# Two-layer transformer trunk with adaptive modulation and two gated attention branches

A Trainium2 kernel in Tile, and a series of changes to it. Each change is traced through the code, then its result is given.

The kernel keeps the normalised activations feature-major as a high part `uh` and a low part `ul`, and multiplies them on the tensor engine with weights that are split in the same way. `Stream` loads raw weight halves into five `raw` slots, and each `tick` splits a given number of quarter chunks into the two-slot `wh` and `wl` rings, or into `G` tiles for keys in `in_slots`. `weave` interleaves the mixers with the projection chunks, and `later` defers small jobs by a count of ticks. `out_proj` applies the output weights and gate and updates the residual, and `layer_norm` schedules `make_u`, which fills `uh` and `ul` for the next layer. Tile dependencies order reads after writes, and a ring slot passes on when the last access to its earlier tile is done.

## The inputs

The reference program's inputs, by name, type and shape:

~~~text
x: float32 [1, 512, 1024]
c: float32 [1, 1024]
rel_table: float32 [32, 24]
ln_g: float32 [2, 1024]
ln_b: float32 [2, 1024]
w_ada: float32 [2, 1024, 3072]
b_ada: float32 [2, 3072]
w_in: float32 [2, 1024, 8448]
b_gate: float32 [2, 2048]
q_norm_g: float32 [2, 64]
k_norm_g: float32 [2, 64]
w_pa: float32 [2, 512, 1024]
w_pb: float32 [2, 512, 1024]
w_o: float32 [2, 1024, 1024]
~~~

## The kernel

This version passes the check below. Parts that the changes do not touch are left out, as marked.

~~~python
from collections import deque
from contextlib import ExitStack
import numpy as np
import concourse.bass as bass
import concourse.tile as tile
from concourse import mybir
from concourse._compat import with_exitstack
from concourse.masks import make_identity
F32 = mybir.dt.float32
F32R = mybir.dt.float32r
AF = mybir.ActivationFunctionType
OP = mybir.AluOpType
AX = mybir.AxisListType
S, D, DEPTH = 512, 1024, 2
NIN = 8448
AQ, AK, AV, AZ = 0, 1536, 3072, 4608
BQ, BK, BZ, GL = 5120, 5632, 5888, 6400
ALPHA = float((2 * DEPTH) ** 0.25)
NEG = -1e30
NG = 40
RATE = 1.1
WARM = (6, 6)
APART = (1, 2)
PIECES = (1, 1, 1, 1, 2, 2, 2, 2, 1, 1, 1, 1, 0, 0, 1, 1)
FIRST = (2, 1, 1, 1, 1, 0, 1, 1)
LN = (3, 4)
_STAT = {}
@with_exitstack
def trunk_kernel(ctx, tc, x, c, rel_table, ln_g, ln_b, w_ada, b_ada, w_in, b_gate,
                 q_norm_g, k_norm_g, w_pa, w_pb, w_o, rope, buckets, out):
    nc = tc.nc
    pe, act, dve, pool, sp = nc.tensor, nc.scalar, nc.vector, nc.gpsimd, nc.sync
    def dram(t, off, ap):
        return bass.AP(tensor=t.tensor, offset=t.offset + off, ap=ap)
    one = ctx.enter_context(tc.tile_pool(name="one", bufs=1))
    ring = ctx.enter_context(tc.tile_pool(name="ring", bufs=2))
    psum = ctx.enter_context(tc.tile_pool(name="psum", bufs=1, space=bass.MemoryType.PSUM))
    dsc = ctx.enter_context(tc.tile_pool(name="dsc", bufs=1, space=bass.MemoryType.DRAM))
    ctx.enter_context(tc.manual_schedule())
    MUL, ADD, SUB = OP.mult, OP.add, OP.subtract
    uid = [0]
    def fresh(p):
        uid[0] += 1
        return f"{p}{uid[0]}"
    class Slots:
        def __init__(self, pool_, tag, n, shape):
            self.pool, self.tag, self.shape = pool_, tag, shape
            self.free_ = deque(range(n))
            self.slot = {}
            self.low = n
        def get(self, dt=F32, shape=None):
            i = self.free_.popleft()
            self.low = min(self.low, len(self.free_))
            n = fresh(self.tag)
            t = self.pool.tile(shape or self.shape, dt, tag=f"{self.tag}_{i}", name=n)
            self.slot[id(t)] = (i, t)
            return t
        def put(self, *ts):
            for t in ts:
                i, _ = self.slot.pop(id(t))
                self.free_.append(i)
    G = Slots(one, "g", NG, [128, 512])
    B1 = Slots(psum, "b", 4, [128, 512])
    def big(tag):
        return psum.tile([128, 1024], F32, tag=tag, name=fresh(tag))
    def tmp4(tag="s"):
        return ring.tile([128, 1024], F32, tag=tag, name=fresh(tag))
    def mm(o, l, r, start, stop):
        pe.matmul(o, l, r, start=start, stop=stop, skip_group_check=True)
    class Stream:
        RAW = 5
        def __init__(self):
            self.loads, self.jobs, self.ready = deque(), deque(), deque()
            self.out = 0
            self.raws = {}
        def add(self, key, raws):
            for k, r in enumerate(raws):
                self.loads.append((key, k, r))
        def prefetch(self):
            while self.loads and self.out < self.RAW:
                key, k, aps = self.loads.popleft()
                t = ring.tile([128, 4, 256], F32, tag="raw", bufs=self.RAW, name=fresh("raw"))
                for dst, src in aps:
                    sp.dma_start(t[:, dst[0]:dst[1], dst[2]:dst[3]], src)
                self.raws[key, k] = t
                self.out += 1
        def taken(self, key, k):
            del self.raws[key, k]
            self.out -= 1
    W = Stream()
    def chunk_aps(mat, n, c0):
        def half(k0):
            return [((0, 4, 0, 256), dram(mat, k0 * 128 * n + c0, [[n, 128], [128 * n, 4], [1, 256]]))]
        return half
    def w_chunk(key, mat, n, c0):
        h = chunk_aps(mat, n, c0)
        return key, [h(0), h(4)]
    def ada_piece(l, cols, k0):
        aps = []
        for s, c0 in enumerate(cols):
            aps.append(((0, 4, s * 128, s * 128 + 128),
                        dram(w_ada[l], k0 * 128 * 3 * D + c0, [[3 * D, 128], [128 * 3 * D, 4], [1, 128]])))
        return aps
    ada_cols = {}
    for g in range(8):
        ada_cols[g] = (g * 128, D + g * 128)
    for g in range(4):
        ada_cols[8 + g] = (2 * D + g * 256, 2 * D + g * 256 + 128)
    hi_lo = {}
    class Held:
        def __init__(self):
            self.tiles = [G.get(F32R, [128, 2, 256]) for _ in range(4)]
        def __getitem__(self, ix):
            k = ix[1]
            if isinstance(k, slice):
                return self.tiles[k.start // 2][:]
            return self.tiles[k // 2][(ix[0], k % 2) + ix[2:]]
    in_slots = {(l, "wo3") for l in range(DEPTH)} | {(l, "bq1") for l in range(1, DEPTH)}
    def drop(key):
        for w in hi_lo.pop(key):
            if isinstance(w, Held):
                G.put(*w.tiles)
    def split_piece(key, p):
        if p == 0:
            if key in in_slots:
                hi, lo = Held(), Held()
            else:
                hi = ring.tile([128, 8, 256], F32R, tag="wh", name=fresh("wh"))
                lo = ring.tile([128, 8, 256], F32R, tag="wl", name=fresh("wl"))
            hi_lo[key] = (hi, lo)
        hi, lo = hi_lo[key]
        raw = W.raws[key, p // 2]
        s, d = slice(2 * (p % 2), 2 * (p % 2) + 2), slice(2 * p, 2 * p + 2)
        act.activation(hi[:, d], raw[:, s], AF.Copy)
# ... lines 135 to 138 left out
    for l in range(DEPTH):
        wl = w_in[l]
        cs = [("bkv", BK), ("bq0", BQ), ("bq1", BQ + 256)]
        for hf in range(2):
            for g in (1, 2, 0):
                cs += [(f"{n}{g}{hf}", b + g * 512 + hf * 256) for n, b in (("v", AV), ("q", AQ), ("k", AK))]
        cs += [("bz0", BZ), ("bz1", BZ + 256), ("az0", AZ), ("az1", AZ + 256)]
        ch = [w_chunk((l, n), wl, NIN, c0) for n, c0 in cs]
        for j in range(4):
            ch.append(w_chunk((l, f"gb{j}"), wl, NIN, GL + D + 256 * j))
            ch.append(w_chunk((l, f"ga{j}"), wl, NIN, GL + 256 * j))
            ch.append(((l, f"pab{j}"), [chunk_aps(m[l], D, 256 * j)(0) for m in (w_pa, w_pb)]))
        for j in range(4):
            ch.append(w_chunk((l, f"wo{j}"), w_o[l], D, 256 * j))
        order.append(ch)
    seq = [k for ch in order for k, _ in ch]
    seq = seq[3:]
    ada_at = {}
    for i in range(24):
        ada_at.setdefault((0, 3 + i), []).append((0, 8 + i // 2, i % 2) if i < 8 else (1, (i - 8) // 2, i % 2))
    for i in range(8):
        ada_at.setdefault((1, 3 + i), []).append((1, 8 + i // 2, i % 2))
    for l in range(DEPTH):
        for i, (k, r) in enumerate(order[l]):
            if l or i >= 3:
                W.add(k, r)
            for (al, g, h) in ada_at.get((l, i), []):
                W.add(("ada", al, g), [None] * 0)
                W.loads.append((("ada", al, g), h, ada_piece(al, ada_cols[g], 4 * h)))
    idn = one.tile([128, 128], F32, name="idn")
    make_identity(nc, idn)
    ones = one.tile([128, 128], F32, name="ones")
    dve.memset(ones, 1.0)
    mhalf = one.tile([128, 1], F32, name="mhalf")
    dve.memset(mhalf, -0.5)
    cols = one.tile([128, 128], F32, name="cols")
    sc = one.tile([128, 8], F32, name="sc")
# ... lines 176 to 178 left out
    aff = one.tile([128, 16], F32, name="aff")
    crow = one.tile([8, 128], F32, name="crow")
    sp.dma_start(crow, dram(c, 0, [[128, 8], [1, 128]]))
    row_src = []
    for l in range(DEPTH):
        row_src += [(8 + 40 * l, 24, b_ada[l]), (32 + 40 * l, 16, b_gate[l])]
    row_src += [(88, 8, ln_g[0]), (96, 8, ln_b[0])]
    def row_load(rows, i):
        at, n, src = row_src[i]
        sp.dma_start(rows[at:at + n, 0:128], dram(src, 0, [[128, n], [1, 128]]))
    def start_constants():
        rows = G.get()
        pool.memset(rows[:, 0:128], 0.0)
        row_load(rows, 0)
        bank = B1.get()
        pe.transpose(bank[:, 0:8], crow, idn[0:8, 0:8])
        act.activation(sc, bank[:, 0:8], AF.Sigmoid)
        dve.tensor_mul(sc, sc, bank[:, 0:8])
        B1.put(bank)
        return rows
    def bias_rows(rows, part):
        s = slice(0, 32) if part == 0 else slice(32, 128)
        bank = B1.get()
        pe.transpose(bank[:, :128], rows[:, 0:128], idn)
        dve.tensor_copy(cols[:, s], bank[:, s])
        B1.put(bank)
        b = bcol[part]
        dve.tensor_scalar(b[:, 8:16], b[:, 8:16], 1.0, None, op0=ADD)
        if part:
            G.put(rows)
    def affine(l):
        dve.tensor_mul(aff[:, 8:16], lncol[0], mod[l][:, 8:16])
        dve.tensor_mul(aff[:, 0:8], lncol[1], mod[l][:, 8:16])
        dve.tensor_add(aff[:, 0:8], aff[:, 0:8], mod[l][:, 0:8])
    arow = dsc.tile([16, 128], F32, name="arow")
    def affine_rows(l):
        affine(l)
        def f():
            b = B1.get()
            pe.transpose(b[0:16, 0:128], aff, idn)
            t = small.tile([16, 128], F32, tag="fr", name=fresh("fr"))
            dve.tensor_copy(t, b[0:16, 0:128])
            B1.put(b)
            sp.dma_start(arow, t)
        later(1, f)
    mod = [one.tile([128, 16], F32, name=f"mod{l}") for l in range(DEPTH)]
    gate = {}
    accs = {}
    def acc_tile():
        return ring.tile([128, 256], F32, tag="acc", bufs=4, name=fresh("acc"))
    def ada_pool(raw, h):
        a = acc_tile()
        pool.tensor_tensor(out=raw, in0=raw, in1=sc[:, 4 * h:4 * h + 4, None].to_broadcast([128, 4, 256]), op=MUL)
        pool.tensor_tensor(out=raw[:, 0:2], in0=raw[:, 0:2], in1=raw[:, 2:4], op=ADD)
        pool.tensor_tensor(out=a, in0=raw[:, 0], in1=raw[:, 1], op=ADD)
        return a
    def ada_dve(a, raw, h, k, first):
        col = sc[:, 4 * h + k:4 * h + k + 1]
        if first:
            dve.tensor_scalar(a, raw[:, k], col, None, op0=MUL)
        else:
            dve.scalar_tensor_tensor(a, raw[:, k], col, a, op0=MUL, op1=ADD)
    def ada_step(key, h, raw):
        _, l, g = key
        a = ada_pool(raw, h)
        if h == 0:
            accs[key] = a
        else:
            b = accs.pop(key)
            pool.tensor_tensor(out=a, in0=a, in1=b, op=ADD)
            later(4, lambda: ada_sum(l, g, [a]))
    def ada_sum(l, g, a2):
        b = B1.get()
        for i, a in enumerate(a2):
            if g < 8:
                for j in range(2):
                    mm(b[:, j:j + 1], a[:, 128 * j:128 * j + 128], ones[:, 0:1], i == 0 and j == 0, a is a2[-1])
            else:
                mm(b[:, 0:256], ones, a, i == 0, a is a2[-1])
        if g < 8:
            dve.tensor_add(mod[l][:, g::8], b[:, 0:2], bcol[l][:, g::8])
        else:
            gt = gate_tile(l, (g - 8) // 2)
            s = slice(256 * (g % 2), 256 * (g % 2) + 256)
            dve.tensor_add(gt[:, s], b[:, 0:256], gt[:, s])
        B1.put(b)
    def gate_tile(l, hh):
        if (l, hh) not in gate:
            t = one.tile([128, 512], F32, tag=f"gate{hh}", name=fresh("gate"))
            sp.dma_start(t, dram(b_ada[l], 2 * D + 512 * hh, [[0, 128], [1, 512]]))
            gate[l, hh] = t
        return gate[l, hh]
    state = {"i": 0, "p": 0, "t": 0}
    ada_done = set()
    def pump_ada():
        for (key, k) in list(W.raws):
            if key[0] == "ada":
                raw = W.raws[key, k]
                ada_step(key, k, raw)
                W.taken(key, k)
                return
    later_q = []
    def later(n, f):
        later_q.append([state["t"] + n, f])
    def run_later(force=False):
        due = [q for q in later_q if force or q[0] <= state["t"]]
        for q in due:
            later_q.remove(q)
            q[1]()
        return bool(due)
    def tick(n=1):
        state["t"] += 1
        run_later()
        for _ in range(n):
            p = state["p"]
            if state["i"] < len(seq):
                split_piece(seq[state["i"]], p)
                W.prefetch()
            state["p"] = (p + 1) % 4
            if p == 3:
                state["i"] += 1
            if p % 2:
                pump_ada()
                W.prefetch()
    uh = one.tile([128, 8, 512], F32R, name="uh")
    ul = one.tile([128, 8, 512], F32R, name="ul")
    def feature_unit(w, kts, o, nt, src, on_done):
        hi, lo = w
        n = slice(nt * 128, nt * 128 + 128)
        for j, kt in enumerate(kts):
            h_, l_ = src(j)
            mm(o, hi[:, kt, n], h_, j == 0, False)
            mm(o, hi[:, kt, n], l_, False, False)
            mm(o, lo[:, kt, n], h_, False, j == len(kts) - 1)
            if len(kts) == 8 and j == 3:
                yield
        on_done(o)
        yield
    def u_src(j):
        return uh[:, j], ul[:, j]
    def feature_chunk(key, on_done):
        w = hi_lo.pop(key)
        for nt in range(2):
            o = B1.get()
            for _ in feature_unit(w, range(8), o, nt, u_src, lambda o: on_done(nt, o)):
                tick()
                yield
            B1.put(o)
    def token_mms(w, o, toks):
        hi, lo = w
        for kt in range(8):
            mm(o, uh[:, kt, toks], hi[:, kt], kt == 0, False)
            mm(o, uh[:, kt, toks], lo[:, kt], False, False)
            mm(o, ul[:, kt, toks], hi[:, kt], False, kt == 7)
    def token_chunk(key, tok, on_done):
        w = hi_lo[key]
        for rp in range(2):
            o = B1.get()
            for r2 in range(2):
                r = 2 * rp + r2
                token_mms(w, o[:, 256 * r2:256 * r2 + 256], tok(r))
                if r2:
                    on_done(rp, o)
                if rp and r2:
                    drop(key)
                tick()
                yield
            B1.put(o)
    tvec = dsc.tile([24, 1024], F32, name="tvec")
    tz0 = dsc.tile([8, 128, 384], F32, name="tz0")
    tz12 = dsc.tile([8, 128, 2, 128], F32, name="tz12")
    def build_bias():
        hot = [G.get(), G.get()]
        tb = G.get()
        for h in range(2):
            pool.memset(hot[h], 0.0)
            sp.dma_start(hot[h][0:33], buckets[:, 512 * h:512 * h + 512])
        pool.memset(tb[:, 0:128], 0.0)
        pool.memset(tb[32:33, 0:128], 1.0)
        sp.dma_start(tb[0:32, 0:24], rel_table)
        def rows_():
            for h in range(2):
                p = B1.get()
                mm(p, tb[:, 0:128], hot[h], True, True)
                v = G.get()
                act.activation(v[0:24], p[0:24], AF.Copy)
                B1.put(p)
                sp.dma_start(tvec[:, 512 * h:512 * h + 512], v[0:24])
                G.put(v)
            G.put(tb, *hot)
        def tiles():
            td = tvec[:]
            sp.dma_start(tz0, dram(td, 127, [[1024, 8], [-1, 128], [1, 384]]))
            for g in (1, 2):
                sp.dma_start(tz12[:, :, g - 1],
                             dram(td, 1024 * 8 * g + 256 + 256 * g + 127, [[1024, 8], [-1, 128], [1, 128]]))
        later(8, rows_)
        later(10, tiles)
    def load_bias(st, hf):
        for h in range(4):
            st["b0", hf, h] = G.get()
            pool.dma_start(st["b0", hf, h][:, 0:384], tz0[4 * hf + h])
        for pr in range(2):
            st["b12", hf, pr] = G.get()
            h0 = 4 * hf + 2 * pr
            pool.dma_start(st["b12", hf, pr].rearrange("p (h k) -> p h k", h=2),
                           tz12[h0:h0 + 2].rearrange("h q g k -> q h (g k)"))
    ropec = one.tile([128, 2, 4, 64], F32, name="ropec")
    gtab = [[one.tile([128, 4, 64], F32, name=f"gt{a}{b}") for b in range(2)] for a in range(2)]
    grow = one.tile([128, 2, 2, 64], F32, name="grow")
    def rope_loads(l):
        if l == 0:
            for j in range(2):
                sp.dma_start(ropec[:, j], dram(rope, j * 512 * 64, [[64, 128], [128 * 64, 4], [1, 64]]))
        for a, g in enumerate((q_norm_g, k_norm_g)):
            sp.dma_start(grow[:, a, 0], dram(g[l], 0, [[0, 128], [1, 64]]))
    def rope_tables(l):
        for a in range(2):
            for hh in range(2):
                for s in range(2):
                    o = 32 * hh + 16 * s
                    pool.tensor_copy(grow[:, a, 1, o:o + 16], grow[:, a, 0, 32 * hh + 16 * (1 - s):][:, :16])
            for b in range(2):
                pool.tensor_tensor(out=gtab[a][b], in0=ropec[:, b],
                                   in1=grow[:, a, b:b + 1].to_broadcast([128, 4, 64]), op=MUL)
    small = ring
    def norm_copy(src, nh):
        f = 2 * nh * 64
        xq = G.get()
        act.activation(xq[:, 0:f].rearrange("p (r d) -> p r d", r=2), src, AF.Copy)
        return xq
    def norm_stat(xq, nh):
        ng = 2 * nh
        f = ng * 64
        sq = tmp4("s")
        act.activation(sq[:, 0:f], xq[:, 0:f], AF.Square)
        st = small.tile([128, 4, 8], F32, tag="nst", name=fresh("nst"))
        dve.tensor_reduce(out=st[:, 0, 0:ng], in_=sq[:, 0:f].rearrange("p (g d) -> p g d", d=64), op=ADD, axis=AX.X)
        v, y = st[:, 0, 0:ng], st[:, 1, 0:ng]
        dve.tensor_scalar(v, v, 1.0 / 64, 1e-6, op0=MUL, op1=ADD)
        pool.tensor_tensor(out=y, in0=v, in1=mhalf.to_broadcast([128, ng]), op=OP.pow)
        return st
# ... lines 421 to 444 left out
    def newton(v, y, t):
        dve.tensor_mul(t, y, y)
        dve.tensor_mul(t, t, v)
        dve.tensor_scalar(t, t, -0.5, 1.5, op0=MUL, op1=ADD)
        dve.tensor_mul(y, y, t)
    def b_copy_kv(rp, o, st):
        if "v" not in st:
            st["v"] = G.get()
        st["xk", rp] = norm_copy(o[:, :, 0:128], 2)
        act.activation(st["v"].rearrange("p (r d) -> p r d", r=4)[:, 2 * rp:2 * rp + 2], o[:, :, 128:256], AF.Copy)
    def b_copy_q(ch, rp, o, st):
        st["xq", ch, rp] = norm_copy(o, 4)
# ... lines 457 to 459 left out
        def A(i):
            kind, ch, rp = items[i]
            stat[i] = norm_stat(st["xk", rp] if kind == "k" else st["xq", ch, rp], 2 if kind == "k" else 4)
# ... lines 463 to 501 left out
    def mixer_b(st, ys):
        subs = [(r, hp) for r in range(4) for hp in range(4)]
        def Q(i):
# ... lines 505 to 509 left out
            q = small.tile([128, 2, 256], F32R, tag="qst", name=fresh("qst"))
# ... lines 511 to 516 left out
        def L(i):
# ... lines 518 to 523 left out
            sm = small.tile([128, 3, 2], F32, tag="bst", name=fresh("bst"))
# ... lines 525 to 533 left out
        def T(i):
            st["pt", i] = transpose_p(st.pop(("p", i)))
        def V(i):
            r, hp = subs[i]
            pt = st.pop(("pt", i)).rearrange("p (e k q) -> p e k q", e=2, k=4)
            v = st["v"].rearrange("p (r h d) -> p r h d", r=4, h=2)
            o = B1.get()
            for k in range(4):
                for e in range(2):
                    mm(o[64 * e:64 * e + 64, 0:128], v[:, k, hp // 2], pt[:, e, k], k == 0, k == 3)
            dve.tensor_copy(ys[hp][:, 128 * r:128 * r + 128], o[:, 0:128])
            B1.put(o)
        yield from pipeline(len(subs), Q, L, T, V, lambda i: True, st["more"])
    def transpose_p(p):
        t = big("T")
        for j in range(8):
            pe.transpose(t[:, 128 * j:128 * j + 128], p[:, 128 * j:128 * j + 128], idn)
        pt = tmp4("pt")
        act.activation(pt, t, AF.Copy)
        return pt
# ... lines 554 to 577 left out
    fscr = [dsc.tile([512, 8], F32, name=f"fscr{h}") for h in range(2)]
    frow = [dsc.tile([32, 128], F32, name=f"frow{h}") for h in range(2)]
    def mixer_a(st, hf, ys, more=()):
        n12, n0 = ("st12", hf), ("st0", hf)
        st[n12] = small.tile([128, 4, 4, 2], F32, tag="st12", name=fresh("st12"))
        st[n0] = small.tile([128, 4, 4, 2], F32, tag="st0", name=fresh("st0"))
        subs = [(k, pr, pp) for k in (1, 0) for pr in range(2) for pp in range(2)]
        def L(i):
# ... lines 586 to 604 left out
            sm = small.tile([128, 2, 2], F32, tag="ast", name=fresh("ast"))
# ... lines 606 to 625 left out
        def T(i):
            st["pt", i] = transpose_p(st.pop(("p", i)))
# ... lines 628 to 666 left out
        def need(i):
            k, pr, pp = subs[i]
            return all(("k", g, hf, pr) in st for g in ((1, 2) if k else (0,)))
# ... lines 670 to 675 left out
        s0 = small.tile([128, 4, 4, 2], F32, tag="st0p", name=fresh("st0p"))
        pool.dma_start(s0.rearrange("p r h s -> p (r h s)"), fscr[hf].rearrange("(i r) x -> i (r x)", r=4))
        s12 = st[n12]
        ft = small.tile([128, 6, 16], F32, tag="ft", name=fresh("ft"))
# ... lines 680 to 691 left out
        def spread():
            b = B1.get()
            pe.transpose(b[0:32, 0:128], ft[:, 0:2].rearrange("p f x -> p (f x)"), idn)
            fr = small.tile([32, 128], F32, tag="fr", name=fresh("fr"))
# ... lines 696 to 699 left out
            for pr in range(2):
                for f in range(2):
                    t = G.get()
                    for e in range(2):
                        pool.dma_start(t[64 * e:64 * e + 64],
                                       dram(fd, (16 * f + 4 * (2 * pr + e)) * 128, [[0, 64], [1, 512]]))
                    fb[pr, f] = t
        def combine():
            for pr in range(2):
                f0, f12 = fb[pr, 0], fb[pr, 1]
                o0, o12 = st.pop(("os", hf, 0, pr)), st.pop(("os", hf, 1, pr))
                ph = "p (r i) -> p r i"
                dve.tensor_tensor(out=f0.rearrange(ph, r=4), in0=o0.rearrange("p (i r) -> p r i", r=4),
# ... lines 713 to 718 left out
                ys[2 * hf + pr] = y
        later(4, factors)
        later(5, spread)
        later(9, combine)
    def weave(main, fill, rate):
        credit = 0.0
        filling = True
        for n in main:
            credit = max(credit, 1.0) if n == "need" else credit + n * rate
            while credit >= 1.0 and filling:
                credit -= 1.0
                f = next(fill, "end")
                if f == "end":
                    filling = False
                if f == "block":
                    break
            if n == "need" and not filling:
                run_later(True)
        for f in fill:
            if f == "block":
                assert run_later(True)
    def evac_qk(st, kind, g, hf, scale):
        def f(nt, o):
            t = G.get()
            if g:
                act.activation(t.rearrange("p (r i) -> p r i", r=4), o.rearrange("p (i r) -> p r i", r=4),
                               AF.Copy, scale=scale)
            else:
                act.activation(t, o, AF.Copy, scale=scale)
            st[kind, g, hf, nt] = t
        return f
    def evac_v(st, g, hf):
        def f(rp, o):
            t = G.get()
            act.activation(t, o, AF.Copy)
            st["vt", g, hf, rp] = t
            st["v", g, hf, rp] = t.rearrange("p (r d) -> p r d", r=2)
        return f
    def shift_v(st, hf):
        tiles = [G.get(), G.get()]
        for j, t in enumerate(tiles):
            st["vst", hf, j] = t
            st["vs", hf, j] = t.rearrange("p (r d) -> p r d", r=2)
        for s in range(3):
            d = st["vs", hf, s // 2][:, s % 2]
            sp.dma_start(d[0:64], st["v", 0, hf, s // 2][64:128, s % 2])
            sp.dma_start(d[64:128], st["v", 0, hf, (s + 1) // 2][0:64, (s + 1) % 2])
    def half_chunks(l, st, hf):
        for g in (1, 2, 0):
            tok = (lambda r: slice(r, 512, 4)) if g else (lambda r: slice(128 * r, 128 * r + 128))
            yield from token_chunk((l, f"v{g}{hf}"), tok, evac_v(st, g, hf))
            if g == 0:
                shift_v(st, hf)
            yield from feature_chunk((l, f"q{g}{hf}"), evac_qk(st, "q", g, hf, 0.125))
            yield from feature_chunk((l, f"k{g}{hf}"), evac_qk(st, "k", g, hf, 1.0))
    def z_chunks(l, zs):
        for n in ("bz0", "bz1", "az0", "az1"):
            def f(nt, o):
                t = G.get()
                act.activation(t, o, AF.Copy)
                zs[n[:2], 2 * int(n[2]) + nt] = t
            yield from feature_chunk((l, n), f)
    xs = dsc.tile([512, 1024], F32, name="xs")
    def make_u(r, h, u):
        b = B1.get()
        for k in range(4):
            pe.transpose(b[:, 128 * k:128 * k + 128], u[:, 512 * h + 128 * k:512 * h + 128 * k + 128], idn)
        bv = b.rearrange("p (k t) -> p k t", k=4)
        ks, ts = slice(4 * h, 4 * h + 4), slice(128 * r, 128 * r + 128)
        act.activation(uh[:, ks, ts], bv, AF.Copy)
        dve.tensor_sub(ul[:, ks, ts], bv, uh[:, ks, ts].bitcast(F32))
        B1.put(b)
    def first_chunks(l, st, keep):
        big_o = {"bkv": big("L"), "bq0": big("T")}
        def unit(n, r):
            token_mms(hi_lo[l, n], big_o[n][:, 256 * r:256 * r + 256], slice(128 * r, 128 * r + 128))
            if r % 2:
                o = big_o[n].rearrange("p (r n) -> p r n", r=4)[:, r - 1:r + 1]
                if n == "bkv":
                    b_copy_kv(r // 2, o, st)
                else:
                    b_copy_q(0, r // 2, o, st)
        for r in range(4):
            for i, n in enumerate(("bkv", "bq0")):
                unit(n, r)
                keep()
                tick(FIRST[2 * r + i])
        drop((l, "bkv"))
        drop((l, "bq0"))
        for _ in token_chunk((l, "bq1"), lambda r: slice(128 * r, 128 * r + 128),
                             lambda rp, o: b_copy_q(1, rp, o.rearrange("p (r n) -> p r n", r=2), st)):
            keep()
    def warm(o, n):
        for _ in range(n):
            mm(o[:, 0:128], idn, ones, True, True)
    def start_layer0(st):
        bk, bq = big("L"), big("T")
        b1 = [B1.get(), B1.get()]
        raws, xts, wsl, us, sums, parts = {}, {}, {}, {}, {}, {}
        pair = []
        def load(kt):
            if kt > 7:
                return
            for h in range(2):
                raw = ring.tile([128, 4, 256], F32, tag="raw", bufs=Stream.RAW, name=fresh("raw"))
                for dst, src in ada_piece(0, ada_cols[kt], 4 * h):
                    sp.dma_start(raw[:, dst[0]:dst[1], dst[2]:dst[3]], src)
                raws[kt, h] = raw
            x_t = G.get()
            sp.dma_start(x_t.rearrange("p (r d) -> p r d", r=4),
                         dram(x, kt * 128, [[D, 128], [128 * D, 4], [1, 128]]))
            xts[kt] = x_t
            w = tmp4("s" if kt % 2 else "pt")
            sp.dma_start(w[:, 0:768], dram(w_in[0], kt * 128 * NIN + BQ, [[NIN, 128], [1, 768]]))
            wsl[kt] = w
        def ada0(kt):
            if kt == 0:
                sums[0] = [acc_tile()]
                for k in range(4):
                    ada_dve(sums[0][0], raws[0, 0], 0, k, k == 0)
                del raws[0, 0]
            else:
                sums[kt] = [ada_pool(raws.pop((kt, 0)), 0)]
        def ada1(kt, ks):
            apart = kt in APART
            if apart and 0 in ks:
                sums[kt].append(acc_tile())
            for k in ks:
                ada_dve(sums[kt][-1], raws[kt, 1], 1, k, apart and k == 0)
            if 3 in ks:
                del raws[kt, 1]
        def wsplit(kt):
            w = wsl.pop(kt)
            if kt % 2 == 0:
                pair.append([ring.tile([128, 2048], F32R, tag=t, name=fresh(t)) for t in ("wh", "wl")])
            o = 1024 * (kt % 2)
            hi, lo = (t[:, o:o + 768] for t in pair[-1])
            act.activation(hi, w[:, 0:768], AF.Copy)
            dve.tensor_sub(lo, w[:, 0:768], hi.bitcast(F32))
            parts[kt] = hi, lo
        def modulate(kt):
            xt = xts.pop(kt)
            b = B1.get()
            for r in range(4):
                pe.transpose(b[:, 128 * r:128 * r + 128], xt[:, 128 * r:128 * r + 128], idn)
            G.put(xt)
            ada_sum(0, kt, sums.pop(kt))
            u = us[kt] = G.get()
            act.activation(u, b, AF.Identity, bias=mod[0][:, kt:kt + 1], scale=mod[0][:, 8 + kt:9 + kt])
            B1.put(b)
            act.activation(uh[:, kt], u, AF.Copy)
        def low(kt):
            u = us.pop(kt)
            dve.tensor_sub(ul[:, kt], u, uh[:, kt].bitcast(F32))
            G.put(u)
        def products(kt, rs):
            hi, lo = parts[kt]
            for r in rs:
                ts = slice(128 * r, 128 * r + 128)
                dst = [bq[:, 256 * r:256 * r + 256], b1[r // 2][:, 256 * (r % 2):256 * (r % 2) + 256],
                       bk[:, 256 * r:256 * r + 256]]
                for j, (a, w_) in enumerate(((uh, hi), (uh, lo), (ul, hi))):
                    for n in range(3):
                        mm(dst[n], a[:, kt, ts], w_[:, 256 * n:256 * n + 256],
                           kt == 0 and j == 0 and r % 2 == 0, kt == 7 and j == 2)
        load(0)
        rows = start_constants()
# ... lines 886 to 894 left out
        for kt in range(8):
            more = kt + 1 < 8
            if more:
# ... lines 898 to 900 left out
                ada1(kt + 1, range(2))
            low(kt)
            if more:
                ada1(kt + 1, range(2, 4))
# ... lines 905 to 910 left out
            if kt == 5:
                W.prefetch()
                for hh in range(2):
                    gate_tile(0, hh)
        rope_tables(0)
        bias_rows(rows, 1)
        tick(4)
        for rp in range(2):
            b_copy_kv(rp, bk.rearrange("p (r n) -> p r n", r=4)[:, 2 * rp:2 * rp + 2], st)
# ... lines 920 to 925 left out
    def silu_gate(ys, zs, kind, n, outs):
        z = zs.pop((kind, n))
        s = G.get()
        act.activation(s, z, AF.Sigmoid)
        dve.tensor_mul(z, z, s)
        y = ys.pop(n)
        dve.tensor_mul(y, y, z)
        G.put(s, z)
# ... lines 934 to 938 left out
    def merge_chunks(l, ya, yb, b_done, zs, merged, preload):
        outs = {"az": {}, "bz": {}}
        todo = deque([(k, n) for k in ("bz", "az") for n in range(4)])
        def advance():
            if todo:
                k, n = todo[0]
                ys = ya if k == "az" else yb
                if n in ys and (k == "az" or "b" in b_done):
                    todo.popleft()
                    silu_gate(ys, zs, k, n, outs[k])
                    return True
            return False
        for j in range(4):
            sg = {}
            def gate_evac(br):
                def f(nt, o):
                    t = G.get()
                    act.activation(t, o, AF.Sigmoid, bias=gcol[l][:, 8 * br + 2 * j + nt:8 * br + 2 * j + nt + 1])
                    sg[br, nt] = t
                return f
# ... lines 959 to 965 left out
            if j == 3:
                preload(2)
            w = hi_lo.pop((l, f"pab{j}"))
            for nt in range(2):
                for br, k in ((1, "bz"), (0, "az")):
                    o = B1.get()
                    def f(o):
                        dve.tensor_mul(sg[br, nt], sg[br, nt], o)
                    for _ in feature_unit(w, range(4 * br, 4 * br + 4), o, nt, lambda i: outs[k][i], f):
                        tick()
                        yield
                    B1.put(o)
# ... lines 978 to 987 left out
    def out_proj(l, merged, xt, done):
        def unit(j, r):
            hi, lo = hi_lo[l, f"wo{j}"]
            o = B1.get()
            ts = slice(128 * r, 128 * r + 128)
            ov = o[:, 0:256]
            for kt in range(8):
                h_, l_ = merged[kt]
                mm(ov, h_[:, ts], hi[:, kt], kt == 0, False)
                mm(ov, h_[:, ts], lo[:, kt], False, False)
                mm(ov, l_[:, ts], hi[:, kt], False, kt == 7)
            cs = slice(256 * (j % 2), 256 * (j % 2) + 256)
            t = small.tile([128, 256], F32, tag="wot", name=fresh("wot"))
            dve.tensor_mul(t, ov, gate[l, j // 2][:, cs])
            xv = xt[r][j // 2][:, cs]
            dve.scalar_tensor_tensor(xv, xv, ALPHA, t, op0=MUL, op1=ADD)
            B1.put(o)
            if j == 0:
                bn[r] = small.tile([128, 4, 6], F32, tag="bn", bufs=4, name=fresh("bn"))
            dve.bn_stats(bn[r][:, j], xv)
        bn = {}
        plan = [(0, r) for r in range(4)] + [(1, r) for r in range(4)] + [(j, r) for r in range(4) for j in (2, 3)]
        first = seq.index((l, "wo1"))
        goal = 0
        for (j, r), n in zip(plan, PIECES):
            goal += n
            unit(j, r)
            if j == 3:
                done(r, bn[r])
            tick(max(0, goal - 4 * (state["i"] - first) - state["p"]))
        for j in range(4):
            drop((l, f"wo{j}"))
    def layer_norm(l, r, xt, rows, bn):
        mv = small.tile([128, 6], F32, tag="mv", bufs=4, name=fresh("mv"))
        dve.bn_aggr(mv[:, 0:2], bn.rearrange("p a b -> p (a b)"))
        dve.tensor_scalar(mv[:, 2:3], mv[:, 1:2], eps, None, op0=ADD)
        pool.tensor_tensor(out=mv[:, 3:4], in0=mv[:, 2:3], in1=mhalf, op=OP.pow)
        last = l == DEPTH - 1
        u = None if last else tmp4("s")
        def normalise():
            newton(mv[:, 2:3], mv[:, 3:4], mv[:, 4:5])
            dve.scalar_tensor_tensor(mv[:, 5:6], mv[:, 0:1], -1.0, mv[:, 3:4], op0=MUL, op1=MUL)
            for h in range(2):
                act.activation(xt[h], xt[h], AF.Identity, scale=mv[:, 3:4], bias=mv[:, 5:6])
                if not last:
                    uv = u[:, 512 * h:512 * h + 512]
                    pool.tensor_tensor(out=uv, in0=xt[h], in1=rows[0][h], op=MUL)
                    pool.tensor_tensor(out=uv, in0=uv, in1=rows[1][h], op=ADD)
        def finish():
            for h in range(2):
                dve.tensor_mul(xt[h], xt[h], rows[0][h])
                dve.tensor_add(xt[h], xt[h], rows[1][h])
                sp.dma_start(dram(out, r * 128 * D + 512 * h, [[D, 128], [1, 512]]), xt[h])
        at_once = r == 3
        if at_once:
            normalise()
        else:
            later(1, normalise)
        if not last:
            later(LN[0] - at_once, lambda: make_u(r, 0, u))
            later(LN[1] - at_once, lambda: make_u(r, 1, u))
        elif at_once:
            run_later(True)
            finish()
        else:
            later(2, finish)
    def row_tiles(src, offs):
        ts = [[G.get() for _ in range(2)] for _ in offs]
        for o, t in zip(offs, ts):
            for h in range(2):
                sp.dma_start(t[h], dram(src, o + 512 * h, [[0, 128], [1, 512]]))
        return ts
    nxt = None
    late_put = []
    for l in range(DEPTH):
# ... lines 1063 to 1066 left out
        else:
            gb = row_tiles(ln_g[l - 1], [0]) + row_tiles(ln_b[l - 1], [0])
            todo = deque([(r, h) for r in range(4) for h in range(2)])
            def keep():
                if todo:
                    r, h = todo.popleft()
                    t = nxt[r][h]
                    pool.tensor_tensor(out=t, in0=t, in1=gb[0][h], op=MUL)
                    pool.tensor_tensor(out=t, in0=t, in1=gb[1][h], op=ADD)
                    sp.dma_start(xs[128 * r:128 * r + 128, 512 * h:512 * h + 512], t)
                    G.put(t)
            first_chunks(l, st, keep)
            while todo:
                keep()
            G.put(*gb[0], *gb[1])
            for t in late_put.pop():
                G.put(*t)
        yb = {n: G.get() for n in range(4)}
# ... lines 1085 to 1087 left out
        def preload(n):
            for r in range(len(xt), min(len(xt) + n, 4)):
                xt[r] = [G.get(), G.get()]
                for h in range(2):
                    sp.dma_start(xt[r][h], src[128 * r:128 * r + 128, 512 * h:512 * h + 512])
        def main():
            yield from b_prepare(st)
            yield from mixer_b(st, yb)
            b_done["b"] = True
            G.put(st["v"], st["ks", 0], st["ks", 1])
            yield from mixer_a(st, 0, ya, deque([lambda: None] * 4 + [lambda: load_bias(st, 1)]))
            yield from mixer_a(st, 1, ya)
        def fill():
            yield from half_chunks(l, st, 0)
            yield from half_chunks(l, st, 1)
            yield from z_chunks(l, zs)
            yield from merge_chunks(l, ya, yb, b_done, zs, merged, preload)
        weave(main(), fill(), RATE)
        if l + 1 < DEPTH:
            rope_loads(l + 1)
            later(2, lambda: rope_tables(l + 1))
            later(1, lambda: affine_rows(l + 1))
        preload(4)
        if l + 1 < DEPTH:
            rows = []
            later(3, lambda: rows.extend(row_tiles(arow[:], [D, 0])))
        else:
            rows = row_tiles(ln_g[l], [0]) + row_tiles(ln_b[l], [0])
        out_proj(l, merged, xt, lambda r, bn: layer_norm(l, r, xt[r], rows, bn))
        for t in merged.values():
            G.put(*t)
        if l + 1 < DEPTH:
            for hh in range(2):
                gate_tile(l + 1, hh)
            late_put.append(rows)
        nxt = xt
    _STAT["low"] = (G.low, B1.low)
_INS = ['x', 'c', 'rel_table', 'ln_g', 'ln_b', 'w_ada', 'b_ada', 'w_in', 'b_gate',
        'q_norm_g', 'k_norm_g', 'w_pa', 'w_pb', 'w_o', 'rope', 'buckets']
_OUTS = [((1, 512, 1024), 'float32')]
def _shape_constants():
    t = np.arange(S)
    inv = np.float32(10000.0) ** (-np.arange(0, 32, 2, dtype=np.float32) / np.float32(32))
    ang = np.stack([(t // 64).astype(np.float32)[:, None] * inv, (t % 64).astype(np.float32)[:, None] * inv], 1)
    ang = np.repeat(ang[:, :, None, :], 2, axis=2).astype(np.float64)
    sign = np.array([-1.0, 1.0])[None, None, :, None]
    rope = np.stack([np.cos(ang), np.sin(ang) * sign]).reshape(2, S, 64).astype(np.float32)
    def bucket(rel):
        a = np.abs(rel)
        af = np.maximum(a, 1).astype(np.float32)
        large = 8 + (np.log(af / np.float32(8)) / np.float32(np.log(128.0)) * np.float32(8)).astype(np.int32)
        return np.where(rel > 0, 16, 0) + np.where(a < 8, a, np.minimum(large, 15))
    hot = np.zeros((33, 1024), np.float32)
    hot[32] = NEG
    for c0, n, step, dil in ((0, 255, 1, 1), (512, 127, 1, 4), (768, 127, 4, 16)):
        for k in range(-n, n + 1):
            if k % step == 0 and abs(k // step) <= 64:
                hot[bucket(np.array(k // step * dil)), c0 + n + k] = 1.0
                hot[32, c0 + n + k] = 0.0
    return rope, hot
def kernel(**inputs):
# ... lines 1149 to 1153 left out
    for name in _INS:
        a = np.ascontiguousarray(inputs[name])
        arrays[f"in_{name}_dram"] = a
        args.append(nc.dram_tensor(f"in_{name}_dram", a.shape, mybir.dt.from_np(a.dtype), kind="ExternalInput").ap())
    for i, (shape, dtype) in enumerate(_OUTS):
        dt = mybir.dt.from_np(np.dtype(dtype))
        args.append(nc.dram_tensor(f"out_{i}_dram", shape, dt, kind="ExternalOutput").ap())
# ... lines 1161 to 1165 left out
~~~

## The check

Each version is built for the chip and then run in the instruction-level simulator with its race detector on. The run must end, and the outputs must be finite and agree with the reference within bounds. A version can fail by a data race (a PSUM bank conflict among them), a semaphore race, a deadlock, NaN or inf, wrong values, a read of memory that it has not written, or a refusal by the build. The simulator fills memory that was never written with NaN and refuses most reads of bytes that still belong to an earlier tile. Tile gives a tile its slot at its first write; tiles of one tag take their slots in the order in which the code first writes them, while other ready work may be reordered; a deadlock over slots is found when the kernel is built.

## Change 1, to the kernel above

This one passes the check and is taken as given; a later change starts from it.

~~~diff
--- before.py
+++ after.py
@@ -157,7 +157,7 @@
     for i in range(24):
         ada_at.setdefault((0, 3 + i), []).append((0, 8 + i // 2, i % 2) if i < 8 else (1, (i - 8) // 2, i % 2))
     for i in range(8):
-        ada_at.setdefault((1, 3 + i), []).append((1, 8 + i // 2, i % 2))
+        ada_at.setdefault((1, 9 + i), []).append((1, 8 + i // 2, i % 2))
     for l in range(DEPTH):
         for i, (k, r) in enumerate(order[l]):
             if l or i >= 3:
@@ -1121,7 +1121,6 @@
                 gate_tile(l + 1, hh)
             late_put.append(rows)
         nxt = xt
-    _STAT["low"] = (G.low, B1.low)
 _INS = ['x', 'c', 'rel_table', 'ln_g', 'ln_b', 'w_ada', 'b_ada', 'w_in', 'b_gate',
         'q_norm_g', 'k_norm_g', 'w_pa', 'w_pb', 'w_o', 'rope', 'buckets']
 _OUTS = [((1, 512, 1024), 'float32')]
~~~

## Change 2, on top of change 1

~~~diff
--- before.py
+++ after.py
@@ -22,9 +22,8 @@
 WARM = (6, 6)
 APART = (1, 2)
 PIECES = (1, 1, 1, 1, 2, 2, 2, 2, 1, 1, 1, 1, 0, 0, 1, 1)
-FIRST = (2, 1, 1, 1, 1, 0, 1, 1)
-LN = (3, 4)
-_STAT = {}
+FIRST = (2, 1, 1, 1, 1, 0, 0, 1)
+LN = (4, 5)
 @with_exitstack
 def trunk_kernel(ctx, tc, x, c, rel_table, ln_g, ln_b, w_ada, b_ada, w_in, b_gate,
                  q_norm_g, k_norm_g, w_pa, w_pb, w_o, rope, buckets, out):
~~~

The change sets the seventh entry of `FIRST` to 0, sets `LN` to (4, 5), and removes the `_STAT` definition. Two things are to be checked: whether each `make_u` is issued before `unit` reads its rows and its `u` can share the two `s` slots without a cyclic wait, and whether all four pieces of every later chunk are split before its matmuls read them.

`done(r, ...)` runs at entries 9, 11, 13 and 15 of `plan`, one tick per entry. With T ticks counted at entry 15, `LN` of (4, 5) issues `make_u` for row 0 at T-2 and T-1, row 1 at T and T+1, row 2 at T+2 and T+3, row 3 at T+3 and T+4. `first_chunks` ticks from T+2, so every row precedes its first `unit`. Row 2's `u` takes row 0's `s` slot at T-1, after that row's last transpose in `later_q` order. Row 3's `u` is written at T and waits for row 1's transposes of T+1. Those need row 1's `u`, written earlier on `pool`, `idn` and a bank, so no circle forms.

`goal` ends at 18: `wo1`, `wo2`, `wo3`, `bkv` and two pieces of `bq0`. `FIRST` adds seven: two complete `bq0` before its first `unit`, four complete `bq1`, one opens `v10`. The four ticks of `bq1` split three pieces of `v10` and one of `q10`. Each chunk thereafter, up to `out_proj`, completes its successor, and opens the one after only behind its own last matmul.

Verdict: it passes the check.

Result: the version passed the check.

## Change 3, on top of change 2

~~~diff
--- before.py
+++ after.py
@@ -245,7 +245,7 @@
         else:
             b = accs.pop(key)
             pool.tensor_tensor(out=a, in0=a, in1=b, op=ADD)
-            later(4, lambda: ada_sum(l, g, [a]))
+            later(2, lambda: ada_sum(l, g, [a]))
     def ada_sum(l, g, a2):
         b = B1.get()
         for i, a in enumerate(a2):
@@ -264,7 +264,7 @@
     def gate_tile(l, hh):
         if (l, hh) not in gate:
             t = one.tile([128, 512], F32, tag=f"gate{hh}", name=fresh("gate"))
-            sp.dma_start(t, dram(b_ada[l], 2 * D + 512 * hh, [[0, 128], [1, 512]]))
+            pool.dma_start(t, dram(b_ada[l], 2 * D + 512 * hh, [[0, 128], [1, 512]]))
             gate[l, hh] = t
         return gate[l, hh]
     state = {"i": 0, "p": 0, "t": 0}
~~~

The change issues `ada_sum` two ticks after the final pool add instead of four, and moves the `gate_tile` load from the `sp` queue to the `pool` queue. Two things are to be checked: whether each `ada_sum` finds a free `B1` bank and a finished accumulator, and whether the gate load's wait for its `gate` slot holds back no pool work on which that slot's release depends.

A deferred `ada_sum` is called from `run_later`, at the head of a `tick` or forced by `weave`. The chunk loop that ticks holds one of the four `B1` banks, and `ada_sum` takes one and returns it in the same call. Its operand `a` was last written by `pool.tensor_tensor(out=a, in0=a, in1=b, op=ADD)`, issued before `later`, so the matmul waits on that write whatever the delay. The `acc` ring has four slots, and the slot of `a` is wanted again four pumps on. That is at least eight pieces, at one piece per tick in the chunk loops, well behind the read two ticks on.

Each tag `gate0` and `gate1` has one slot. The layer 0 loads, at `kt == 5`, find it empty. The layer 1 loads follow `out_proj`, where all 16 `dve.tensor_mul(t, ov, gate[l, j // 2][:, cs])` are already issued. The pool work ahead of those on `dve`, such as the `OP.pow` that feeds `newton`, stands before the load in the pool queue. Row 3's `u` writes wait on transposes of row 1, not on a gate. The load therefore waits on nothing queued behind it.

Verdict: it passes the check.

Result: the version passed the check.

## Change 4, to the kernel above

~~~diff
--- before.py
+++ after.py
@@ -22,7 +22,7 @@
 WARM = (6, 6)
 APART = (1, 2)
 PIECES = (1, 1, 1, 1, 2, 2, 2, 2, 1, 1, 1, 1, 0, 0, 1, 1)
-FIRST = (2, 1, 1, 1, 1, 0, 1, 1)
+FIRST = (1, 1, 1, 1)
 LN = (3, 4)
 _STAT = {}
 @with_exitstack
@@ -799,10 +799,10 @@
                 else:
                     b_copy_q(0, r // 2, o, st)
         for r in range(4):
-            for i, n in enumerate(("bkv", "bq0")):
+            for n in ("bkv", "bq0"):
                 unit(n, r)
                 keep()
-                tick(FIRST[2 * r + i])
+                tick(FIRST[r])
         drop((l, "bkv"))
         drop((l, "bq0"))
         for _ in token_chunk((l, "bq1"), lambda r: slice(128 * r, 128 * r + 128),
@@ -1014,7 +1014,7 @@
             unit(j, r)
             if j == 3:
                 done(r, bn[r])
-            tick(max(0, goal - 4 * (state["i"] - first) - state["p"]))
+            tick(n)
         for j in range(4):
             drop((l, f"wo{j}"))
     def layer_norm(l, r, xt, rows, bn):
~~~

The change sets `FIRST` to four ones indexed by row in `first_chunks`, and makes `out_proj` tick by each `PIECES` entry rather than up to the running goal. Two things are to be checked: whether all four pieces of `bq0` are split before its first `unit` reads them, and whether splits issued in `out_proj` take `wh` and `wl` slots without blocking the matmuls that release them.

`split_piece` fills `d = slice(2 * p, 2 * p + 2)`, so a chunk needs four pieces for its eight `kt`. `tick(4)` splits `v10` before the first chunk, and the printed chunk loops spend four ticks each, so `out_proj` of layer 0 starts with `wo0` split and the stream at `wo1`. `PIECES` sums to 18: four pieces each for `wo1`, `wo2`, `wo3` and `bkv`, then pieces 0 and 1 of `bq0`. `unit("bkv", 0)` is followed by `tick(1)`, which splits piece 2. `unit("bq0", 0)` comes next, and `token_mms` reads `hi[:, kt]` for `kt` up to 7. Piece 3 is issued only in the tick after it, so `kt` 6 and 7 are read unwritten.

In `out_proj`, `wo2` opens after entry 4 in the slot of `wo0`, `bkv` after entry 8 in that of `wo1`, and `bq0` after `unit(2, 3)` in that of `wo2`. `wo3` lies in `G` tiles. Each slot's last matmul is issued by then, so this place holds. The unsplit quarter of `bq0` still carries bytes of `wo2`, and the matmul reads them.

Verdict: it reads memory that it has not written, or goes out of bounds.

Result: the version read memory that it had not written, or went out of bounds.

~~~text
RuntimeError: Attempt to read data for sbuf tensor wh856_5891 (id: 637) accessed memory that's potentially conflicting with
  - wh808_5477 (line 128, id: 603)
~~~
